# Expert item loop: token gather split into two separately signalled halves, with the gate transposes moved to another PSUM bank

A Trainium2 kernel in raw Bass, reviewed for correctness before it was run.

## The reference

~~~python
import math
import jax, jax.numpy as jnp
from jax import lax
import numpy as np
D_MODEL = 1024
BATCH = 1
SEQ = 256
DEPTH = 2
HEAD_DIM = 64
N_HEADS = D_MODEL // HEAD_DIM
N_HEADS_DIL = (3 * N_HEADS) // 4
N_HEADS_FOX = N_HEADS - N_HEADS_DIL
D_DIL = N_HEADS_DIL * HEAD_DIM
D_FOX = N_HEADS_FOX * HEAD_DIM
D_MIX = D_DIL + D_FOX
D_PROJ = 3 * D_DIL + 3 * D_FOX + N_HEADS_FOX
DILATED_PATTERNS = ((128, 1), (512, 4), (2048, 16))
BLOCK = 128
ROPE_THETA = 10000.0
N_EXPERTS = 16
N_GROUPS = 4
EXPERTS_PER_GROUP = N_EXPERTS // N_GROUPS
TOP_K = 2
D_FF_EXPERT = D_MODEL
DEEPNORM_ALPHA = (2.0 * DEPTH) ** 0.25
DEEPNORM_BETA = (8.0 * DEPTH) ** -0.25
LN_EPS = 1e-5
RMS_EPS = 1e-6
kernel_name = 'hymba_longnet_fox_grouped_moe_deepnorm'
def layer_norm(x, g, b):
    xf = x.astype(jnp.float32)
    mu = jnp.mean(xf, axis=-1, keepdims=True)
    var = jnp.mean(jnp.square(xf - mu), axis=-1, keepdims=True)
    return ((xf - mu) * lax.rsqrt(var + LN_EPS) * g + b).astype(x.dtype)
def rms_norm(x, g):
    xf = x.astype(jnp.float32)
    ms = jnp.mean(jnp.square(xf), axis=-1, keepdims=True)
    return (xf * lax.rsqrt(ms + RMS_EPS) * g).astype(x.dtype)
def rope(t, pos):
    half = HEAD_DIM // 2
    inv = ROPE_THETA ** (-jnp.arange(half, dtype=jnp.float32) / half)
    ang = pos[:, None] * inv[None, :]
    cos, sin = jnp.cos(ang), jnp.sin(ang)
    t1 = t[..., :half].astype(jnp.float32)
    t2 = t[..., half:].astype(jnp.float32)
    return jnp.concatenate([t1 * cos - t2 * sin, t2 * cos + t1 * sin], axis=-1).astype(t.dtype)
def dilated_branch(q, k, v, window, dil):
    B, H, S, hd = q.shape
    L = S // dil
    steps = window // dil
    nb = -(-L // BLOCK)
    Lp = nb * BLOCK
    def fold(t):
        t = t.reshape(B, H, L, dil, hd).transpose(0, 1, 3, 2, 4)
        t = jnp.pad(t, ((0, 0), (0, 0), (0, 0), (0, Lp - L), (0, 0)))
        return t.reshape(B, H, dil, nb, BLOCK, hd)
    def with_prev(t):
        prev = jnp.pad(t[:, :, :, :-1], ((0, 0), (0, 0), (0, 0), (1, 0), (0, 0), (0, 0)))
        return jnp.concatenate([prev, t], axis=4)
    qb = fold(q)
    kw = with_prev(fold(k))
    vw = with_prev(fold(v))
    s = jnp.einsum('bhrnqd,bhrnkd->bhrnqk', qb, kw).astype(jnp.float32) * (hd ** -0.5)
    qi = jnp.arange(BLOCK)[:, None]
    ki = jnp.arange(2 * BLOCK)[None, :]
    delta = BLOCK + qi - ki
    kidx = jnp.arange(nb)[:, None, None] * BLOCK - BLOCK + ki
    valid = (delta >= 0) & (delta <= steps) & (kidx >= 0)
    s = jnp.where(valid, s, -jnp.inf)
    m = jnp.max(s, axis=-1)
    p = jnp.exp(s - m[..., None])
    l = jnp.sum(p, axis=-1)
    o = jnp.einsum('bhrnqk,bhrnkd->bhrnqd', p.astype(v.dtype), vw).astype(jnp.float32) / l[..., None]
    def unfold(t):
        t = t.reshape((B, H, dil, Lp) + t.shape[5:])[:, :, :, :L]
        t = jnp.swapaxes(t, 2, 3)
        return t.reshape((B, H, S) + t.shape[4:])
    return unfold(o), unfold(m), unfold(l)
def dilated_attention(q, k, v):
    res = [dilated_branch(q, k, v, w, r) for (w, r) in DILATED_PATTERNS]
    o_all = jnp.stack([r_[0] for r_ in res])
    m_all = jnp.stack([r_[1] for r_ in res])
    l_all = jnp.stack([r_[2] for r_ in res])
    wts = l_all * jnp.exp(m_all - jnp.max(m_all, axis=0, keepdims=True))
    wts = wts / jnp.sum(wts, axis=0, keepdims=True)
    return jnp.sum(o_all * wts[..., None], axis=0).astype(q.dtype)
def forgetting_attention(q, k, v, logf):
    B, H, S, hd = q.shape
    nb = S // BLOCK
    c = jnp.cumsum(logf.astype(jnp.float32), axis=-1)
    qb = q.reshape(B, H, nb, BLOCK, hd).transpose(2, 0, 1, 3, 4)
    cq = c.reshape(B, H, nb, BLOCK).transpose(2, 0, 1, 3)
    kpos = jnp.arange(S)
    def block(args):
        q_i, c_i, i = args
        s = jnp.einsum('bhqd,bhkd->bhqk', q_i, k).astype(jnp.float32) * (hd ** -0.5)
        s = s + c_i[..., :, None] - c[:, :, None, :]
        qpos = i * BLOCK + jnp.arange(BLOCK)
        s = jnp.where(kpos[None, :] <= qpos[:, None], s, -jnp.inf)
        p = jax.nn.softmax(s, axis=-1)
        return jnp.einsum('bhqk,bhkd->bhqd', p.astype(v.dtype), v)
    o = lax.map(block, (qb, cq, jnp.arange(nb)))
    return o.transpose(1, 2, 0, 3, 4).reshape(B, H, S, hd)
def hybrid_mixer(h, w_in, b_forget, g_dil, g_fox, w_out):
    B, S, _ = h.shape
    z = h @ w_in
    cuts = np.cumsum([D_DIL, D_DIL, D_DIL, D_FOX, D_FOX, D_FOX]).tolist()
    qa, ka, va, qf, kf, vf, zf = jnp.split(z, cuts, axis=-1)
    def heads(t, n):
        return t.reshape(B, S, n, HEAD_DIM).transpose(0, 2, 1, 3)
    def merge(t):
        return t.transpose(0, 2, 1, 3).reshape(B, S, -1)
    pos = jnp.arange(S, dtype=jnp.float32)
    o_dil = dilated_attention(rope(heads(qa, N_HEADS_DIL), pos),
                              rope(heads(ka, N_HEADS_DIL), pos),
                              heads(va, N_HEADS_DIL))
    logf = jax.nn.log_sigmoid((zf + b_forget).astype(jnp.float32)).transpose(0, 2, 1)
    o_fox = forgetting_attention(heads(qf, N_HEADS_FOX), heads(kf, N_HEADS_FOX),
                                 heads(vf, N_HEADS_FOX), logf)
    y = jnp.concatenate([rms_norm(merge(o_dil), g_dil), rms_norm(merge(o_fox), g_fox)], axis=-1)
    return y @ w_out
def grouped_moe(h, w_router, b_router, w_gate, w_up, w_down):
    B, S, D = h.shape
    xt = h.reshape(-1, D)
    T = xt.shape[0]
    logits = (xt @ w_router).astype(jnp.float32) + b_router.astype(jnp.float32)
    probs = jax.nn.softmax(logits, axis=-1)
    grp = probs.reshape(T, N_GROUPS, EXPERTS_PER_GROUP)
    gscore = jnp.sum(lax.top_k(grp, TOP_K)[0], axis=-1)
    gsel = jnp.argmax(gscore, axis=-1)
    in_grp = jnp.take_along_axis(grp, gsel[:, None, None], axis=1)[:, 0]
    gv, gi = lax.top_k(in_grp, TOP_K)
    experts = gsel[:, None] * EXPERTS_PER_GROUP + gi
    gates = gv / jnp.sum(gv, axis=-1, keepdims=True)
    TK = T * TOP_K
    flat_e = experts.reshape(-1).astype(jnp.int32)
    flat_t = jnp.repeat(jnp.arange(T, dtype=jnp.int32), TOP_K)
    flat_g = gates.reshape(-1)
    order = jnp.argsort(flat_e, stable=True)
    se = flat_e[order]
    counts = jnp.bincount(flat_e, length=N_EXPERTS)
    pcounts = (counts + BLOCK - 1) // BLOCK * BLOCK
    pends = jnp.cumsum(pcounts)
    pstarts = pends - pcounts
    starts = jnp.cumsum(counts) - counts
    dest = pstarts[se] + (jnp.arange(TK) - starts[se])
    NB = -(-TK // BLOCK) + N_EXPERTS
    rows = NB * BLOCK
    row_tok = jnp.full((rows,), T, jnp.int32).at[dest].set(flat_t[order])
    row_gate = jnp.zeros((rows,), jnp.float32).at[dest].set(flat_g[order])
    blk_e = jnp.minimum(jnp.searchsorted(pends, jnp.arange(NB) * BLOCK, side='right'), N_EXPERTS - 1)
    xpad = jnp.concatenate([xt, jnp.zeros((1, D), xt.dtype)], axis=0)
    xb = xpad[row_tok].reshape(NB, BLOCK, D)
    def expert_block(args):
        xblk, e = args
        a = jax.nn.silu(xblk @ w_gate[e]) * (xblk @ w_up[e])
        return a @ w_down[e]
    yb = lax.map(expert_block, (xb, blk_e)).reshape(rows, D).astype(jnp.float32)
    out = jnp.zeros((T + 1, D), jnp.float32).at[row_tok].add(yb * row_gate[:, None])[:T]
    return out.reshape(B, S, D).astype(h.dtype)
def setup_inputs(seed: int = 0) -> dict:
    key = jax.random.key(seed)
    ks = jax.random.split(key, 16)
    f32 = jnp.float32
    def nrm(k, shape, scale):
        return jax.random.normal(k, shape, f32) * scale
    x = jax.random.normal(ks[0], (BATCH, SEQ, D_MODEL), f32)
    col_scale = jnp.concatenate([
        jnp.ones((2 * D_DIL,), f32), jnp.full((D_DIL,), DEEPNORM_BETA, f32),
        jnp.ones((2 * D_FOX,), f32), jnp.full((D_FOX,), DEEPNORM_BETA, f32),
        jnp.ones((N_HEADS_FOX,), f32)])
    w_in = nrm(ks[1], (DEPTH, D_MODEL, D_PROJ), D_MODEL ** -0.5) * col_scale
    b_forget = 3.0 + nrm(ks[2], (DEPTH, N_HEADS_FOX), 0.5)
    g_dil = 1.0 + nrm(ks[3], (DEPTH, D_DIL), 0.02)
    g_fox = 1.0 + nrm(ks[4], (DEPTH, D_FOX), 0.02)
    w_out = nrm(ks[5], (DEPTH, D_MIX, D_MODEL), D_MIX ** -0.5 * DEEPNORM_BETA)
    ln1_g = 1.0 + nrm(ks[6], (DEPTH, D_MODEL), 0.02)
    ln1_b = nrm(ks[7], (DEPTH, D_MODEL), 0.02)
    w_router = nrm(ks[8], (D_MODEL, N_EXPERTS), D_MODEL ** -0.5)
    b_router = nrm(ks[9], (N_EXPERTS,), 0.01)
    w_gate = nrm(ks[10], (DEPTH, N_EXPERTS, D_MODEL, D_FF_EXPERT), D_MODEL ** -0.5)
    w_up = nrm(ks[11], (DEPTH, N_EXPERTS, D_MODEL, D_FF_EXPERT), D_MODEL ** -0.5)
    w_down = nrm(ks[12], (DEPTH, N_EXPERTS, D_FF_EXPERT, D_MODEL), D_FF_EXPERT ** -0.5 * DEEPNORM_BETA)
    ln2_g = 1.0 + nrm(ks[13], (DEPTH, D_MODEL), 0.02)
    ln2_b = nrm(ks[14], (DEPTH, D_MODEL), 0.02)
    return {'x': x, 'w_in': w_in, 'b_forget': b_forget, 'g_dil': g_dil, 'g_fox': g_fox,
            'w_out': w_out, 'ln1_g': ln1_g, 'ln1_b': ln1_b, 'w_router': w_router,
            'b_router': b_router, 'w_gate': w_gate, 'w_up': w_up, 'w_down': w_down,
            'ln2_g': ln2_g, 'ln2_b': ln2_b}
def reference(x, w_in, b_forget, g_dil, g_fox, w_out, ln1_g, ln1_b, w_router,
              b_router, w_gate, w_up, w_down, ln2_g, ln2_b):
    h = x
    for l in range(DEPTH):
        y = hybrid_mixer(h, w_in[l], b_forget[l], g_dil[l], g_fox[l], w_out[l])
        h = layer_norm(DEEPNORM_ALPHA * h + y, ln1_g[l], ln1_b[l])
        y = grouped_moe(h, w_router, b_router, w_gate[l], w_up[l], w_down[l])
        h = layer_norm(DEEPNORM_ALPHA * h + y, ln2_g[l], ln2_b[l])
    return h
_drawn_inputs = setup_inputs
def setup_inputs(seed=0):
    import zlib
    import numpy as np
    out = dict(_drawn_inputs(seed))
    spreads = {}
    factors = {'g_fox': 3.08, 'g_dil': 3.034}
    for name, (base, spread) in spreads.items():
        noise = np.random.default_rng([zlib.crc32(name.encode()), seed]).standard_normal(out[name].shape)
        drawn = base * np.exp(spread * noise) if base else spread * noise
        out[name] = __import__('jax').numpy.asarray(drawn.astype(out[name].dtype))
    for name, factor in factors.items():
        out[name] = (out[name] * factor).astype(out[name].dtype)
    return out
~~~

## The kernel before

This version passed the check below.

Parts that the change does not touch are left out, as marked.

~~~python
from contextlib import ExitStack
import numpy as np
import concourse.bass as bass
from concourse import mybir
ALU = mybir.AluOpType
ACT = mybir.ActivationFunctionType
AX = mybir.AxisListType
F32 = mybir.dt.float32
I32 = mybir.dt.int32
P = 128
DEPTH, SEQ, D = 2, 256, 1024
HD = 64
N_DIL, N_FOX = 12, 4
HEADS = N_DIL + N_FOX
PAIRS = HEADS // 2
D_DIL, D_FOX = N_DIL * HD, N_FOX * HD
Q_DIL, K_DIL, V_DIL = 0, D_DIL, 2 * D_DIL
Q_FOX = 3 * D_DIL
K_FOX, V_FOX = Q_FOX + D_FOX, Q_FOX + 2 * D_FOX
ZF = V_FOX + D_FOX
TB = SEQ // P
KB = D // P
CH = 512
N_CH = ZF // CH
ROPE_CH = 2 * D_DIL // CH
NEXP, NGRP, EPG = 16, 4, 4
W = 64
MOST = NEXP + (2 * SEQ - 1) // (P + 1)
ITEMS = MOST + 1
SLOTS = 12
TURNS = NEXP + 1
ALPHA = (2.0 * DEPTH) ** 0.25
LN_EPS, RMS_EPS = 1e-5, 1e-6
INV_SCALE = 8.0
NEG = -1e30
SKEYS = P + SEQ
C_ID, C_AID = 0, P
C_TRI0, C_TRI1 = 2 * P, 2 * P + SEQ
C_MDIL = C_TRI1 + SEQ
C_MFOX = C_MDIL + SKEYS
C_COS = C_MFOX + SKEYS
C_IOTA = C_COS + TB * 2 * 32
C_PLACES = C_IOTA + SEQ
C_UP = C_PLACES + 3 * P
C_LO = C_UP + 8 * 16
C_L16 = C_LO + 8 * 16
C_END = C_L16 + NEXP * NEXP
def constants():
# ... lines 49 to 72 left out
    t[:, C_UP:C_UP + 128] = np.tile((i4[None] > i4[:, None]).astype(np.float32).ravel(), 8)
    t[:, C_LO:C_LO + 128] = np.tile((i4[None] < i4[:, None]).astype(np.float32).ravel(), 8)
# ... lines 75 to 81 left out
def build(nc, x, w_in, b_forget, g_dil, g_fox, w_out, ln1_g, ln1_b, w_router, b_router,
          w_gate, w_up, w_down, ln2_g, ln2_b, consts, out):
    with ExitStack() as ctx:
        def sb(name, shape, dt=F32):
            return ctx.enter_context(nc.sbuf_tensor(name, shape, dt))
        def sem(name):
            return ctx.enter_context(nc.semaphore(name))
# ... lines 89 to 143 left out
        lo = ctx.enter_context(nc.psum_tensor("lo", [P, 4, 512], F32))
        acc = ctx.enter_context(nc.psum_tensor("acc", [P, 4, 512], F32))
# ... lines 146 to 212 left out
        CONST_LOADS = 3
        SMALL = 4 * 16
        block = ctx.enter_context(nc.Block())
        @block.sync
        def _(sp):
# ... lines 218 to 231 left out
            sp.dma_start(h[:], x_v).then_inc(x_full, 16)
            def load_item(layer, expert, turn):
                for s in range(SLOTS):
                    k = 2 * (s % 4)
                    sp.wait_ge(ring_free[s], turn)
                    src = expert_v[s // 4][:, bass.ds(layer, 1), bass.ds(expert, 1), k:k + 2, :]
                    sp.dma_start(ring[:, s, :], src.rearrange("p l e k f -> p (l e k) f")).then_inc(ring_full[s], 16)
            with sp.Fori(0, DEPTH) as l:
                turn = sp.snap(l * TURNS + 1)
                for c in range(N_CH):
# ... lines 242 to 250 left out
                    for half in range(2):
                        s = 2 * c + half
                        sp.wait_ge(ring_free[s], turn)
                        src = w_in_v[:, bass.ds(l, 1), 4 * half:4 * half + 4, c * CH:(c + 1) * CH]
                        sp.dma_start(ring[:, s, :].rearrange("p (k n) -> p k n", k=4),
# ... lines 256 to 279 left out
        def _(pe):
            def turn_block(src, t):
                for b in range(2):
                    for i in range(4):
                        k = 4 * b + i
                        mm = nc.tensor.transpose(lo[:, 2 * t + b, i * P:(i + 1) * P], src[:, t, k * P:(k + 1) * P],
                                                 ident)
                    mm.then_inc(turned, 1)
            def seed(t):
                for half in range(2):
                    nc.tensor.matmul(acc[:, 2 * t + half, :], alpha_ident, h[:, t, half * 512:(half + 1) * 512],
                                     start=True, stop=False, skip_group_check=True)
            def turn_qk(l, p, release=None):
                if p >= 1:
                    pe.wait_ge(qkT_ready, l * PAIRS + p)
                cols = head_cols(2 * p)
                for i in range(4):
                    mm = nc.tensor.transpose(acc[:, 0, i * P:(i + 1) * P],
                                             z[:, i % 2, cols[i // 2]:cols[i // 2] + P], ident)
                    if release is not None and i == 0:
                        mm.then_inc(release, 1)
                mm.then_inc(qkT_done, 1)
            def scores(l, p):
                pe.wait_ge(qkT_ready, l * PAIRS + p + 1)
                for i in range(2):
# ... lines 305 to 310 left out
                    f = hd - N_DIL
                    mm = nc.tensor.matmul(lo[:, i, 0:P], qk[:, 0, :], qk[:, 2, :], start=True, stop=not fox,
                                          skip_group_check=True)
                    mm = nc.tensor.matmul(lo[:, i, P:SKEYS], qk[:, 1, :], qk[:, 2:4, :].rearrange("p a b -> p (a b)"),
                                          start=False, stop=not fox, skip_group_check=True)
                    if fox:
                        nc.tensor.matmul(lo[:, i, 0:P], decay[:, 0, f, :], tri0[:, 0:P], start=False, stop=False,
                                         skip_group_check=True)
                        nc.tensor.matmul(lo[:, i, P:SKEYS], decay[:, 0, f, :], tri0, start=False, stop=False,
                                         skip_group_check=True)
                        mm = nc.tensor.matmul(lo[:, i, 2 * P:SKEYS], decay[:, 1, f, :], tri1[:, P:SEQ], start=False,
                                              stop=True, skip_group_check=True)
                    mm.then_inc(scores_done, 1)
            def turn_probs(l, p):
                for i in range(2):
# ... lines 326 to 329 left out
                    for b in range(3):
                        mm = nc.tensor.transpose(lo[:, 2 + i, b * P:(b + 1) * P],
                                                 probs[:, hd % 4, b * P:(b + 1) * P], ident)
                    mm.then_inc(probsT_done, 1)
            def weigh_values(l, p):
                for i in range(2):
                    hd = 2 * p + i
                    v = head_cols(hd)[2]
                    pe.wait_ge(probsT_ready, l * HEADS + hd + 1)
                    if hd >= 2 and i == 0:
                        pe.wait_ge(mixed_done, l * HEADS + hd)
                    at = i * 2 * HD
                    nc.tensor.matmul(acc[:, 1, at:at + HD], probsT[:, i, 0:P], z[:, 0, v:v + HD],
                                     start=True, stop=True, skip_group_check=True)
                    nc.tensor.matmul(acc[:, 1, at + HD:at + 2 * HD], probsT[:, i, P:2 * P], z[:, 0, v:v + HD],
                                     start=False, stop=False, skip_group_check=True)
                    nc.tensor.matmul(acc[:, 1, at + HD:at + 2 * HD], probsT[:, i, 2 * P:3 * P], z[:, 1, v:v + HD],
                                     start=False, stop=True, skip_group_check=True).then_inc(pv_done, 1)
            def gather(turn, release=None):
                pe.wait_ge(place_ready, turn)
                for k in range(KB):
                    for t in range(TB):
                        mm = nc.tensor.matmul(lo[:, 2 + k // 4, (k % 4) * P:(k % 4 + 1) * P],
                                              h[:, t, k * P:(k + 1) * P], place_t[:, t],
                                              start=(k % 4 == 0 and t == 0), stop=(t == 1), skip_group_check=True)
                        if release is not None and k == 0 and t == 0:
                            mm.then_inc(release, 1)
                mm.then_inc(gathered, 1)
            def halves(bank, lhsT, s, kk, start, stop):
                for half in range(2):
                    at = kk * D + half * 512
                    mm = nc.tensor.matmul(lo[half * W:(half + 1) * W, bank, :], lhsT, ring[:, s, at:at + 512],
                                          start=start, stop=stop, skip_group_check=True)
                return mm
            def turn_gates():
                for t in range(TB):
                    mm = nc.tensor.transpose(lo[:, 2, t * P:(t + 1) * P], place_tg[:, t], ident)
                mm.then_inc(placeT_done, 1)
            def narrow_item(full, g, turn):
                for m, done in enumerate((gate_done, up_done)):
                    for s in range(4):
                        pe.wait_ge(ring_full[4 * m + s], full)
                        for kk in range(2):
                            k = 2 * s + kk
                            mm = halves(m, xg[:, k, 0:W], 4 * m + s, kk, k == 0, k == KB - 1)
                            if m == 1 and k == 0:
                                mm.then_inc(ring_free[3], 1)
                        mm.then_inc(done if s == 3 else ring_free[4 * m + s], 1)
                gather(turn + 1, ring_free[7])
                pe.wait_ge(act_ready, g + 1)
                for b in range(4):
                    mm = nc.tensor.transpose(lo[:, 1, b * P:(b + 1) * P], act[:, b * P:(b + 1) * P], ident)
                mm.then_inc(act_turned, 1)
                pe.wait_ge(xg_ready, turn + 1)
                turn_gates()
                pe.wait_ge(act_t_ready, g + 1)
                for s in range(4):
                    pe.wait_ge(ring_full[8 + s], full)
                    for kk in range(2):
                        f = 2 * s + kk
                        at = (f % 4) * P + (f // 4) * W
                        mm = halves(0, act_t[:, at:at + W], 8 + s, kk, f == 0, f == KB - 1)
                    mm.then_inc(down_done if s == 3 else ring_free[8 + s], 1)
                pe.wait_ge(placeT_ready, g + 1)
                pe.wait_ge(y_ready, g + 1)
                for t in range(TB):
                    for half in range(2):
                        r = slice(half * W, (half + 1) * W)
                        mm = nc.tensor.matmul(acc[:, 2 * t + half, :], place_gt[r, t * P:(t + 1) * P], y[r, 0:512],
                                              start=False, stop=True, skip_group_check=True)
                        if t == 0 and half == 0:
                            mm.then_inc(ring_free[11], 1)
                mm.then_inc(scattered, 1)
            def wide_product(bank, lhsT, s, kk, start, stop):
                for half in range(2):
                    at = kk * D + half * 512
                    mm = nc.tensor.matmul(lo[:, bank + half, :], lhsT, ring[:, s, at:at + 512],
                                          start=start, stop=stop, skip_group_check=True)
                    yield half, mm
            def wide_item(last, full, g, turn):
                for m, done in enumerate((gate_done, up_done)):
                    for s in range(4):
                        pe.wait_ge(ring_full[4 * m + s], full)
                        for kk in range(2):
                            k = 2 * s + kk
                            for half, mm in wide_product(2 * m, xg[:, k, :], 4 * m + s, kk, k == 0, k == KB - 1):
                                if last and m == 1 and k == 0 and half == 0:
                                    mm.then_inc(ring_free[3], 1)
                        if s == 3:
                            mm.then_inc(done, 1)
                        elif last:
                            mm.then_inc(ring_free[4 * m + s], 1)
                pe.wait_ge(act_ready, g + 1)
                for b in range(KB):
                    mm = nc.tensor.transpose(lo[:, b // 4, (b % 4) * P:(b % 4 + 1) * P], act[:, b * P:(b + 1) * P],
                                             ident)
                    if last and b == 0:
                        mm.then_inc(ring_free[7], 1)
                mm.then_inc(act_turned, 1)
                gather(turn + 1)
                pe.wait_ge(act_t_ready, g + 1)
                for s in range(4):
                    pe.wait_ge(ring_full[8 + s], full)
                    for kk in range(2):
                        f = 2 * s + kk
                        for half, mm in wide_product(0, act_t[:, f * P:(f + 1) * P], 8 + s, kk, f == 0, f == KB - 1):
                            pass
                    if s == 3:
                        mm.then_inc(down_done, 1)
                    elif last:
                        mm.then_inc(ring_free[8 + s], 1)
                    if s == 0:
                        pe.wait_ge(xg_ready, turn + 1)
                        turn_gates()
                pe.wait_ge(placeT_ready, g + 1)
                pe.wait_ge(y_ready, g + 1)
                for t in range(TB):
                    for half in range(2):
                        mm = nc.tensor.matmul(acc[:, 2 * t + half, :], place_gt[:, t * P:(t + 1) * P],
                                              y[:, half * 512:(half + 1) * 512],
                                              start=False, stop=True, skip_group_check=True)
                        if last and t == 0 and half == 0:
                            mm.then_inc(ring_free[11], 1)
                mm.then_inc(scattered, 1)
            def forget_gates(l):
                pe.wait_ge(small_full, l * SMALL + SMALL)
                for t in range(TB):
                    for k in range(KB):
                        mm = nc.tensor.matmul(acc[:, 1, t * N_FOX:(t + 1) * N_FOX], actT[:, k, t * P:(t + 1) * P],
                                              wf[:, k, :], start=(t == 0 and k == 0), stop=(k == KB - 1),
                                              skip_group_check=True)
                mm.then_inc(forget_z, 1)
            def project(l, c, t, ks, full):
                n = TB * c + t
                if ks[0] == 0:
                    if 2 <= n < 2 + TB * ROPE_CH:
                        pe.wait_ge(z_rope, l * TB * ROPE_CH + n - 1)
                    elif n >= 2:
                        pe.wait_ge(z_copied, l * TB * (N_CH - ROPE_CH) + n - 1 - TB * ROPE_CH)
                for k in ks:
                    if t == 0 and k % 4 == 0:
                        pe.wait_ge(ring_full[2 * c + k // 4], full)
                    mm = nc.tensor.matmul(acc[:, 2 + t, :], actT[:, k, t * P:(t + 1) * P],
                                          ring[:, 2 * c + k // 4, (k % 4) * CH:(k % 4 + 1) * CH],
                                          start=(k == 0), stop=(k == KB - 1), skip_group_check=True)
                    if t == 1 and k == 3:
                        mm.then_inc(ring_free[2 * c], 1)
                    if t == 0 and k == 0 and c >= 1:
                        mm.then_inc(ring_free[2 * c - 1], 1)
                    if k == KB - 1:
                        mm.then_inc(z_done, 1)
            def sum_decay(l):
                pe.wait_ge(decay_ready, l + 1)
                nc.tensor.matmul(acc[:, 1, 0:N_FOX], tri0[:, 0:P], fg[:, 5, 0, :], start=True, stop=True,
                                 skip_group_check=True)
                nc.tensor.matmul(acc[:, 1, N_FOX:2 * N_FOX], ones, fg[:, 5, 0, :], start=False, stop=False,
                                 skip_group_check=True)
                nc.tensor.matmul(acc[:, 1, N_FOX:2 * N_FOX], tri0[:, 0:P], fg[:, 5, 1, :], start=False, stop=True,
                                 skip_group_check=True).then_inc(cum_done, 1)
            pe.wait_ge(ident_full, 16)
            with pe.Fori(0, DEPTH) as l:
# ... lines 491 to 495 left out
                pe.wait_ge(actT_act, l * 10 + 4)
                full = pe.snap(l * (16 * TURNS) + 16)
                for c in range(4):
                    for t in range(TB):
                        project(l, c, t, range(KB), full)
                    if c == 0:
                        forget_gates(l)
                pe.wait_ge(const_full, 16 * CONST_LOADS)
                sum_decay(l)
                halves_of = [(c, t, ks) for c in (4, 5) for t in range(TB) for ks in (range(4), range(4, 8))]
                copied = l * TB * (N_CH - ROPE_CH)
                pe.wait_ge(z_rotated, (l + 1) * TB * ROPE_CH)
                pe.wait_ge(cum_read, l + 1)
                turn_qk(l, 0)
                for p in range(PAIRS + 1):
                    if p < 7:
                        project(l, *halves_of[p], full)
                    if p == 6:
# ... lines 514 to 516 left out
                        pe.wait_ge(z_copied, copied + 6)
                        turn_qk(l, 6, ring_free[2 * N_CH - 1])
                    if p < PAIRS:
                        scores(l, p)
                    if p + 1 < PAIRS and p != 5:
                        turn_qk(l, p + 1)
                    if p >= 1 and p != 6:
                        pe.wait_ge(z_copied, copied + (2 if p <= 4 else 4))
                        turn_probs(l, p - 1)
                        weigh_values(l, p - 1)
# ... lines 527 to 533 left out
                for t in range(TB):
                    pe.wait_ge(actT_dve, l * 2 + t + 1)
                    for k in range(KB):
                        if k == 4:
                            pe.wait_ge(actT_act, l * 10 + 4 + t + 1)
                        for half in range(2):
                            mm = nc.tensor.matmul(acc[:, 2 * t + half, :], actT[:, k, t * P:(t + 1) * P],
                                                  wout[:, k, half * 512:(half + 1) * 512],
                                                  start=False, stop=(k == KB - 1), skip_group_check=True)
                    mm.then_inc(proj_done, 1)
                for t in range(TB):
                    pe.wait_ge(h_ready, 4 * l + 3 + t)
                    turn_block(h, t)
                for t in range(TB):
                    pe.wait_ge(actT_act, l * 10 + 8 + 2 * t)
                    for k in range(KB):
                        mm = nc.tensor.matmul(lo[:, 0, t * NEXP:(t + 1) * NEXP], actT[:, k, t * P:(t + 1) * P],
                                              wr[:, k, :], start=(t == 0 and k == 0), stop=(k == KB - 1),
                                              skip_group_check=True)
                mm.then_inc(logits_done, 1)
                seed(0)
                seed(1)
                pe.wait_ge(sel_ready, l + 1)
                nc.tensor.matmul(lo[:, 1, 0:NEXP], tri0[:, 0:P], sel[:, 0, :], start=True, stop=True,
                                 skip_group_check=True)
                for at, mats in ((NEXP, (ones, tri0[:, 0:P])), (2 * NEXP, (ones, ones))):
                    for t in range(TB):
                        mm = nc.tensor.matmul(lo[:, 1, at:at + NEXP], mats[t], sel[:, t, :], start=False,
                                              stop=(t == 1), skip_group_check=True)
                mm.then_inc(ranks_done, 1)
                turn0 = pe.snap(start + l + 1)
                gather(turn0)
                pe.wait_ge(plan_ready, l + 2)
                n = pe.value_load(n_i[0:1, bass.ds(l, 1)], min_val=NEXP, max_val=MOST)
                with pe.Fori(0, n) as j:
                    g = pe.snap(start + j)
                    turn = pe.snap(turn0 + j)
                    expert = pe.value_load(expert_i[0:1, bass.ds(l * ITEMS + j, 1)], min_val=0, max_val=NEXP - 1)
                    kind = pe.value_load(kind_i[0:1, bass.ds(l * ITEMS + j, 1)], min_val=0, max_val=2)
                    last = pe.value_load(last_i[0:1, bass.ds(l * ITEMS + j, 1)], min_val=0, max_val=1)
                    full = pe.snap(l * (16 * TURNS) + expert * 16 + 32)
                    pe.wait_ge(xg_ready, turn)
                    with pe.If(kind < 1):
                        narrow_item(full, g, turn)
                    with pe.Else():
                        with pe.If(last > 0):
                            wide_item(True, full, g, turn)
                        with pe.Else():
                            wide_item(False, full, g, turn)
        @block.scalar
        def _(a):
# ... lines 585 to 590 left out
            def copy_turned(l, use, banks):
                for b in banks:
                    a.wait_ge(turned, 12 * l + 4 * use + b + 1)
                    t, ks = b // 2, slice(4 * (b % 2), 4 * (b % 2) + 4)
                    nc.scalar.copy(actT[:, ks, t * P:(t + 1) * P], lo[:, b, :].rearrange("p (k s) -> p k s", k=4)
                                   ).then_inc(actT_act, 1)
            def copy_z(l, n):
# ... lines 598 to 631 left out
            with a.Fori(0, DEPTH) as l:
# ... lines 633 to 642 left out
                for p in range(PAIRS + 1):
                    if p in (1, 3, 5):
                        copy_z(l, 8 + p // 2)
                    if p == 6:
                        divide(l, 5)
                        copy_z(l, 11)
                        copy_qk(l, 6)
                    if p + 1 < PAIRS and p != 5:
                        copy_qk(l, p + 1)
                    if p < PAIRS:
                        exponentials(l, p)
                    if p >= 1 and p != 6:
                        divide(l, p - 1)
                    if p == 7:
# ... lines 657 to 666 left out
                    a.wait_ge(turned, 12 * l + 4 + 2 * t + 2)
                    for i in range(4):
                        op = nc.scalar.mul(actT[:, 4 + i, t * P:(t + 1) * P], lo[:, 2 * t + 1, i * P:(i + 1) * P],
                                           gmix[:, 4 + i:5 + i])
                    op.then_inc(actT_act, 1)
                roots(l, 0)
                copy_turned(l, 2, range(4))
                a.wait_ge(shifted, l + 1)
                nc.scalar.activation(rt[:, 1], rt[:, 0], ACT.Exp).then_inc(router_exp, 1)
                a.wait_ge(gathered, a.snap(start + l + 1))
                for b in range(2):
                    op = nc.scalar.copy(xg[:, 4 * b:4 * b + 4, :], lo[:, 2 + b, :].rearrange("p (k s) -> p k s", k=4))
                op.then_inc(xg_ready, 1)
                a.wait_ge(plan_ready, l + 2)
                a.sem_inc(passed, 1)
                n = a.value_load(n_i[0:1, bass.ds(l, 1)], min_val=NEXP, max_val=MOST)
                with a.Fori(0, n) as j:
                    g = a.snap(start + j)
                    kind = a.value_load(kind_i[0:1, bass.ds(l * ITEMS + j, 1)], min_val=0, max_val=2)
                    with a.If(kind < 1):
# ... lines 687 to 701 left out
        def _(v):
            DVE_STEPS = 77
# ... lines 704 to 709 left out
            def layer_norm(l, which, t):
# ... lines 711 to 714 left out
                step(nc.vector.bn_aggr(mv[:, t, :], stats[:, t].rearrange("p a b -> p (a b)")))
                nc.vector.tensor_scalar(lnt[:, 0, t:t + 1], mv[:, t, 1:2], LN_EPS, None, ALU.add).then_inc(var_ready, 1)
                v.wait_ge(ln_full, 64 * l + 32 * (which + 1))
                nc.vector.scalar_tensor_tensor(out=h[:, t, :], in0=acc_tok[:, t, :], scalar=mv[:, t, 0:1],
# ... lines 719 to 723 left out
            def mask(l, p):
                for i in range(2):
# ... lines 726 to 729 left out
                    if hd < N_DIL:
                        op = nc.vector.tensor_tensor(masked[:, i, :], lo[:, i, 0:SKEYS],
                                                     cst[:, C_MDIL:C_MDIL + SKEYS], ALU.add)
                    else:
                        f = hd - N_DIL
                        for t, (c0, c1) in enumerate(((0, P), (P, SKEYS))):
# ... lines 736 to 740 left out
                    step(nc.vector.tensor_reduce(row_max[:, i, 1:2], masked[:, i, P:SKEYS], AX.X, ALU.max))
                    nc.vector.tensor_scalar(neg_max[:, hd % 4, :], row_max[:, i, :], -1 / INV_SCALE, None,
                                            ALU.mult).then_inc(masked_ready, 1)
            def copy_probs(l, p):
# ... lines 745 to 762 left out
            def place_tokens(expert, kind):
                for t in range(TB):
                    op = nc.vector.tensor_scalar(place_t[:, t], places[:, bass.ds(kind * P, P)],
                                                 rank_tab[:, t, bass.ds(expert, 1)], None, ALU.is_equal)
                op.then_inc(place_ready, 1)
            def place_gates(expert, kind):
                for t in range(TB):
                    nc.vector.tensor_scalar(place_tg[:, t], places[:, bass.ds(kind * P, P)],
                                            rank_tab[:, t, bass.ds(expert, 1)], gate_tab[:, t, bass.ds(expert, 1)],
                                            ALU.is_equal, ALU.mult)
            def copy_gathered(turn):
                v.wait_ge(gathered, turn + 1)
                for b in range(2):
                    op = nc.vector.tensor_copy(xg[:, 4 * b:4 * b + 4, :],
                                               lo[:, 2 + b, :].rearrange("p (k s) -> p k s", k=4))
                op.then_inc(xg_ready, 1)
            def copy_gates(g):
                v.wait_ge(placeT_done, g + 1)
                nc.vector.tensor_copy(place_gt, lo[:, 2, 0:SEQ]).then_inc(placeT_ready, 1)
            nc.vector.memset(startf[:], 0.0)
            nc.vector.memset(wide[:], 0.0)
            nc.vector.memset(start_i[:], 0)
            nc.vector.memset(itab[:], 0.0).then_inc(plan_ready, 1)
            v.wait_ge(x_full, 16)
            nc.vector.memset(nsub[:, 0], 0.0).then_inc(h_ready, 1)
            nc.vector.memset(nsub[:, 1], 0.0).then_inc(h_ready, 1)
            with v.Fori(0, DEPTH) as l:
                base[0] = v.snap(l * DVE_STEPS)
                v.wait_ge(plan_ready, l + 1)
                start = v.value_load(start_i[0:1, bass.ds(l, 1)], min_val=0, max_val=MOST * DEPTH)
# ... lines 793 to 821 left out
                step(nc.vector.tensor_tensor(fg[:, 6], fg[:, 1], fg[:, 4], ALU.add))
                step(nc.vector.tensor_scalar(fg[:, 5], fg[:, 6], INV_SCALE, None, ALU.mult))
                for t in range(TB):
                    for f in range(N_FOX):
                        op = nc.vector.tensor_scalar(decay[:, t, f, :], ones, fg[:, 5, t, f:f + 1], None, ALU.mult)
                op.then_inc(decay_ready, 1)
                v.wait_ge(cum_done, l + 1)
                nc.vector.tensor_copy(fg[:, 0].rearrange("p t n -> p (t n)"), acc[:, 1, 0:TB * N_FOX]
                                      ).then_inc(cum_read, 1)
                for p in range(PAIRS + 1):
                    if p == 6:
                        copy_probs(l, 5)
                    if p < PAIRS:
                        mask(l, p)
                    if p >= 1 and p != 6:
                        copy_probs(l, p - 1)
                v.wait_ge(ssq_done, 4 * l + 4)
# ... lines 839 to 843 left out
                v.wait_ge(rms_ready, l + 1)
                nc.vector.tensor_scalar(mixed[:, 0, 0:D_DIL], mixed[:, 0, 0:D_DIL], rms[:, 2, 0, 0:1], None, ALU.mult)
                nc.vector.tensor_scalar(mixed[:, 0, D_DIL:D], mixed[:, 0, D_DIL:D], rms[:, 2, 0, 1:2], None,
                                        ALU.mult).then_inc(normed0, 1)
# ... lines 848 to 874 left out
                ranks(r8[:, 1], r8[:, 0], 2)
                step(nc.vector.tensor_scalar(r8[:, 2], r8[:, 1], 0.5, None, ALU.is_lt))
                chosen = r8[:, 2].unsqueeze(2).to_broadcast([P, 8, 4])
                nc.vector.scalar_tensor_tensor(out=sel[:].rearrange("p t (g i) -> p (t g) i", i=4),
# ... lines 879 to 889 left out
                step(nc.vector.tensor_tensor(rank_tab[:],
                                             lo[:, 1, 0:TB * NEXP].rearrange("p (t e) -> p t e", t=TB), sel[:],
                                             ALU.mult))
                turn0 = v.snap(start + l + 1)
                for t in range(TB):
                    nc.vector.tensor_scalar(place_t[:, t, 0:W], iota[:, 0:W], rank_tab[:, t, 0:1], None, ALU.is_equal)
                for t in range(TB):
                    op = nc.vector.tensor_scalar(place_t[:, t, W:P], iota[:, 0:W], wide_shift[:],
                                                 rank_tab[:, t, 0:1], ALU.add, ALU.is_equal)
                op.then_inc(place_ready, 1)
                count = lo[:, 1, 2 * NEXP:3 * NEXP]
                nc.vector.tensor_scalar(wide[:, 0:NEXP], count, W + 0.5, None, ALU.is_gt)
                step(nc.vector.tensor_scalar(nsub[:, 0], count, P + 0.5, 1.0, ALU.is_gt, ALU.add))
                step(nc.vector.tensor_tensor(kind_step[:, 0], wide[:, 1:NEXP + 1], wide[:, 0:NEXP], ALU.subtract))
# ... lines 904 to 921 left out
                own = l * ITEMS
                nc.vector.tensor_scalar(expert_i[:, bass.ds(own, ITEMS)], itab[:, 0], NEXP - 1.0, None, ALU.min)
                nc.vector.tensor_scalar(kind_i[:, bass.ds(own, ITEMS)], itab[:, 3], -1.0, 0.0, ALU.add, ALU.max)
                nc.vector.tensor_copy(last_i[:, bass.ds(own, ITEMS)], itab[:, 2])
                nc.vector.tensor_copy(n_i[:, bass.ds(l, 1)], nsub[:, 1, NEXP - 1:NEXP])
                step(nc.vector.tensor_tensor(startf[:, bass.ds(l + 1, 1)], startf[:, bass.ds(l, 1)],
                                             nsub[:, 1, NEXP - 1:NEXP], ALU.add))
                nc.vector.tensor_copy(start_i[:, bass.ds(l + 1, 1)], startf[:, bass.ds(l + 1, 1)]
                                      ).then_inc(plan_ready, 1)
                v.wait_ge(plan_ready, l + 2)
                v.wait_ge(gathered, turn0)
                v.sem_inc(passed, 1)
                n = v.value_load(n_i[0:1, bass.ds(l, 1)], min_val=NEXP, max_val=MOST)
                with v.Fori(0, n) as j:
                    g = v.snap(start + j)
                    turn = v.snap(turn0 + j)
                    at = v.snap(l * ITEMS + j)
                    kind = v.value_load(kind_i[0:1, bass.ds(at, 1)], min_val=0, max_val=2)
                    place_gates(v.value_load(expert_i[0:1, bass.ds(at, 1)], min_val=0, max_val=NEXP - 1), kind)
                    place_tokens(v.value_load(expert_i[0:1, bass.ds(at + 1, 1)], min_val=0, max_val=NEXP - 1),
                                 v.value_load(kind_i[0:1, bass.ds(at + 1, 1)], min_val=0, max_val=2))
                    v.wait_ge(up_done, g + 1)
                    v.wait_ge(silu_done, g + 1)
                    v.sem_inc(passed, 1)
                    with v.If(kind < 1):
                        nc.vector.tensor_tensor(act[:, 0:512], lo[:, 1, :], silu[:, 0:512], ALU.mult
                                                ).then_inc(act_ready, 1)
                        copy_gathered(turn)
                        copy_gates(g)
                        v.wait_ge(down_done, g + 1)
                        nc.vector.tensor_copy(y[:, 0:512], lo[:, 0, :]).then_inc(y_ready, 1)
                    with v.Else():
                        for half in range(2):
                            at = slice(half * 512, (half + 1) * 512)
                            op = nc.vector.tensor_tensor(act[:, at], lo[:, 2 + half, :], silu[:, at], ALU.mult)
                        op.then_inc(act_ready, 1)
                        copy_gathered(turn)
                        copy_gates(g)
                        v.wait_ge(down_done, g + 1)
                        for half in range(2):
                            op = nc.vector.tensor_copy(y[:, half * 512:(half + 1) * 512], lo[:, half, :])
                        op.then_inc(y_ready, 1)
                v.wait_ge(scattered, start + n)
                for t in range(TB):
                    layer_norm(l, 1, t)
            assert steps[0] == DVE_STEPS, steps[0]
_INS = ['x', 'w_in', 'b_forget', 'g_dil', 'g_fox', 'w_out', 'ln1_g', 'ln1_b', 'w_router', 'b_router',
        'w_gate', 'w_up', 'w_down', 'ln2_g', 'ln2_b']
def kernel(**inputs):
    import numpy as _np
    import concourse.bacc as _bacc
    from concourse import mybir as _mybir
# ... lines 974 to 976 left out
    for name in _INS + ['consts']:
        a = constants() if name == 'consts' else _np.ascontiguousarray(inputs[name])
        arrays[f"in_{name}_dram"] = a
        args.append(nc.dram_tensor(f"in_{name}_dram", a.shape, _mybir.dt.from_np(a.dtype), kind="ExternalInput").ap())
    args.append(nc.dram_tensor("out_dram", (1, SEQ, D), F32, kind="ExternalOutput").ap())
# ... lines 982 to 985 left out
~~~

## The change

The gather of the next item's tokens is split by PSUM bank, and `gathered` now counts two per gather. The Vector engine can then copy the first half of `xg` while the down product runs. The second half is gathered after the down product, filling the time the Tensor engine would spend waiting for `y`. The gate transposes move to `lo` bank 3, so they need no round trip through `xg_ready`.

~~~diff
--- before.py
+++ after.py
@@ -344,27 +344,27 @@
                     nc.tensor.matmul(acc[:, 1, at + HD:at + 2 * HD], probsT[:, i, P:2 * P], z[:, 0, v:v + HD],
                                      start=False, stop=False, skip_group_check=True)
                     nc.tensor.matmul(acc[:, 1, at + HD:at + 2 * HD], probsT[:, i, 2 * P:3 * P], z[:, 1, v:v + HD],
                                      start=False, stop=True, skip_group_check=True).then_inc(pv_done, 1)
-            def gather(turn, release=None):
-                pe.wait_ge(place_ready, turn)
-                for k in range(KB):
+            def gather(ks, release=None):
+                for k in ks:
                     for t in range(TB):
                         mm = nc.tensor.matmul(lo[:, 2 + k // 4, (k % 4) * P:(k % 4 + 1) * P],
                                               h[:, t, k * P:(k + 1) * P], place_t[:, t],
                                               start=(k % 4 == 0 and t == 0), stop=(t == 1), skip_group_check=True)
-                        if release is not None and k == 0 and t == 0:
+                        if release is not None and k == ks[0] and t == 0:
                             mm.then_inc(release, 1)
-                mm.then_inc(gathered, 1)
+                    if k % 4 == 3:
+                        mm.then_inc(gathered, 1)
             def halves(bank, lhsT, s, kk, start, stop):
                 for half in range(2):
                     at = kk * D + half * 512
                     mm = nc.tensor.matmul(lo[half * W:(half + 1) * W, bank, :], lhsT, ring[:, s, at:at + 512],
                                           start=start, stop=stop, skip_group_check=True)
                 return mm
             def turn_gates():
                 for t in range(TB):
-                    mm = nc.tensor.transpose(lo[:, 2, t * P:(t + 1) * P], place_tg[:, t], ident)
+                    mm = nc.tensor.transpose(lo[:, 3, t * P:(t + 1) * P], place_tg[:, t], ident)
                 mm.then_inc(placeT_done, 1)
             def narrow_item(full, g, turn):
                 for m, done in enumerate((gate_done, up_done)):
                     for s in range(4):
@@ -374,15 +374,16 @@
                             mm = halves(m, xg[:, k, 0:W], 4 * m + s, kk, k == 0, k == KB - 1)
                             if m == 1 and k == 0:
                                 mm.then_inc(ring_free[3], 1)
                         mm.then_inc(done if s == 3 else ring_free[4 * m + s], 1)
-                gather(turn + 1, ring_free[7])
+                pe.wait_ge(place_ready, turn + 1)
+                gather(range(3), ring_free[7])
                 pe.wait_ge(act_ready, g + 1)
                 for b in range(4):
                     mm = nc.tensor.transpose(lo[:, 1, b * P:(b + 1) * P], act[:, b * P:(b + 1) * P], ident)
                 mm.then_inc(act_turned, 1)
-                pe.wait_ge(xg_ready, turn + 1)
                 turn_gates()
+                gather(range(3, 4))
                 pe.wait_ge(act_t_ready, g + 1)
                 for s in range(4):
                     pe.wait_ge(ring_full[8 + s], full)
                     for kk in range(2):
@@ -390,16 +391,15 @@
                         at = (f % 4) * P + (f // 4) * W
                         mm = halves(0, act_t[:, at:at + W], 8 + s, kk, f == 0, f == KB - 1)
                     mm.then_inc(down_done if s == 3 else ring_free[8 + s], 1)
                 pe.wait_ge(placeT_ready, g + 1)
+                gather(range(4, KB), ring_free[11])
                 pe.wait_ge(y_ready, g + 1)
                 for t in range(TB):
                     for half in range(2):
                         r = slice(half * W, (half + 1) * W)
                         mm = nc.tensor.matmul(acc[:, 2 * t + half, :], place_gt[r, t * P:(t + 1) * P], y[r, 0:512],
                                               start=False, stop=True, skip_group_check=True)
-                        if t == 0 and half == 0:
-                            mm.then_inc(ring_free[11], 1)
                 mm.then_inc(scattered, 1)
             def wide_product(bank, lhsT, s, kk, start, stop):
                 for half in range(2):
                     at = kk * D + half * 512
@@ -425,9 +425,11 @@
                                              ident)
                     if last and b == 0:
                         mm.then_inc(ring_free[7], 1)
                 mm.then_inc(act_turned, 1)
-                gather(turn + 1)
+                turn_gates()
+                pe.wait_ge(place_ready, turn + 1)
+                gather(range(4))
                 pe.wait_ge(act_t_ready, g + 1)
                 for s in range(4):
                     pe.wait_ge(ring_full[8 + s], full)
                     for kk in range(2):
@@ -437,20 +439,16 @@
                     if s == 3:
                         mm.then_inc(down_done, 1)
                     elif last:
                         mm.then_inc(ring_free[8 + s], 1)
-                    if s == 0:
-                        pe.wait_ge(xg_ready, turn + 1)
-                        turn_gates()
                 pe.wait_ge(placeT_ready, g + 1)
+                gather(range(4, KB), ring_free[11] if last else None)
                 pe.wait_ge(y_ready, g + 1)
                 for t in range(TB):
                     for half in range(2):
                         mm = nc.tensor.matmul(acc[:, 2 * t + half, :], place_gt[:, t * P:(t + 1) * P],
                                               y[:, half * 512:(half + 1) * 512],
                                               start=False, stop=True, skip_group_check=True)
-                        if last and t == 0 and half == 0:
-                            mm.then_inc(ring_free[11], 1)
                 mm.then_inc(scattered, 1)
             def forget_gates(l):
                 pe.wait_ge(small_full, l * SMALL + SMALL)
                 for t in range(TB):
@@ -561,9 +559,10 @@
                         mm = nc.tensor.matmul(lo[:, 1, at:at + NEXP], mats[t], sel[:, t, :], start=False,
                                               stop=(t == 1), skip_group_check=True)
                 mm.then_inc(ranks_done, 1)
                 turn0 = pe.snap(start + l + 1)
-                gather(turn0)
+                pe.wait_ge(place_ready, turn0)
+                gather(range(KB))
                 pe.wait_ge(plan_ready, l + 2)
                 n = pe.value_load(n_i[0:1, bass.ds(l, 1)], min_val=NEXP, max_val=MOST)
                 with pe.Fori(0, n) as j:
                     g = pe.snap(start + j)
@@ -672,9 +671,9 @@
                 roots(l, 0)
                 copy_turned(l, 2, range(4))
                 a.wait_ge(shifted, l + 1)
                 nc.scalar.activation(rt[:, 1], rt[:, 0], ACT.Exp).then_inc(router_exp, 1)
-                a.wait_ge(gathered, a.snap(start + l + 1))
+                a.wait_ge(gathered, a.snap(2 * start + 2 * l + 2))
                 for b in range(2):
                     op = nc.scalar.copy(xg[:, 4 * b:4 * b + 4, :], lo[:, 2 + b, :].rearrange("p (k s) -> p k s", k=4))
                 op.then_inc(xg_ready, 1)
                 a.wait_ge(plan_ready, l + 2)
@@ -769,17 +768,17 @@
                 for t in range(TB):
                     nc.vector.tensor_scalar(place_tg[:, t], places[:, bass.ds(kind * P, P)],
                                             rank_tab[:, t, bass.ds(expert, 1)], gate_tab[:, t, bass.ds(expert, 1)],
                                             ALU.is_equal, ALU.mult)
-            def copy_gathered(turn):
-                v.wait_ge(gathered, turn + 1)
-                for b in range(2):
-                    op = nc.vector.tensor_copy(xg[:, 4 * b:4 * b + 4, :],
-                                               lo[:, 2 + b, :].rearrange("p (k s) -> p k s", k=4))
-                op.then_inc(xg_ready, 1)
+            def copy_gathered(turn, half):
+                v.wait_ge(gathered, turn * 2 + half + 1)
+                op = nc.vector.tensor_copy(xg[:, 4 * half:4 * half + 4, :],
+                                           lo[:, 2 + half, :].rearrange("p (k s) -> p k s", k=4))
+                if half == 1:
+                    op.then_inc(xg_ready, 1)
             def copy_gates(g):
                 v.wait_ge(placeT_done, g + 1)
-                nc.vector.tensor_copy(place_gt, lo[:, 2, 0:SEQ]).then_inc(placeT_ready, 1)
+                nc.vector.tensor_copy(place_gt, lo[:, 3, 0:SEQ]).then_inc(placeT_ready, 1)
             nc.vector.memset(startf[:], 0.0)
             nc.vector.memset(wide[:], 0.0)
             nc.vector.memset(start_i[:], 0)
             nc.vector.memset(itab[:], 0.0).then_inc(plan_ready, 1)
@@ -928,9 +927,9 @@
                                              nsub[:, 1, NEXP - 1:NEXP], ALU.add))
                 nc.vector.tensor_copy(start_i[:, bass.ds(l + 1, 1)], startf[:, bass.ds(l + 1, 1)]
                                       ).then_inc(plan_ready, 1)
                 v.wait_ge(plan_ready, l + 2)
-                v.wait_ge(gathered, turn0)
+                v.wait_ge(gathered, turn0 * 2)
                 v.sem_inc(passed, 1)
                 n = v.value_load(n_i[0:1, bass.ds(l, 1)], min_val=NEXP, max_val=MOST)
                 with v.Fori(0, n) as j:
                     g = v.snap(start + j)
@@ -945,23 +944,25 @@
                     v.sem_inc(passed, 1)
                     with v.If(kind < 1):
                         nc.vector.tensor_tensor(act[:, 0:512], lo[:, 1, :], silu[:, 0:512], ALU.mult
                                                 ).then_inc(act_ready, 1)
-                        copy_gathered(turn)
                         copy_gates(g)
+                        copy_gathered(turn, 0)
                         v.wait_ge(down_done, g + 1)
                         nc.vector.tensor_copy(y[:, 0:512], lo[:, 0, :]).then_inc(y_ready, 1)
+                        copy_gathered(turn, 1)
                     with v.Else():
                         for half in range(2):
                             at = slice(half * 512, (half + 1) * 512)
                             op = nc.vector.tensor_tensor(act[:, at], lo[:, 2 + half, :], silu[:, at], ALU.mult)
                         op.then_inc(act_ready, 1)
-                        copy_gathered(turn)
                         copy_gates(g)
+                        copy_gathered(turn, 0)
                         v.wait_ge(down_done, g + 1)
                         for half in range(2):
                             op = nc.vector.tensor_copy(y[:, half * 512:(half + 1) * 512], lo[:, half, :])
                         op.then_inc(y_ready, 1)
+                        copy_gathered(turn, 1)
                 v.wait_ge(scattered, start + n)
                 for t in range(TB):
                     layer_norm(l, 1, t)
             assert steps[0] == DVE_STEPS, steps[0]
~~~

## The check

The check is the build for the chip, then a run in the instruction-level simulator with its race detector on. The run must end, and the outputs must be finite and agree with the reference within bounds. The ways it can end:

A. it passes
B. a data race: two accesses to the same memory (SBUF, PSUM or DRAM) that nothing orders, a PSUM bank conflict among them
C. a semaphore race: a wait that different increments can meet, or an increment or clear that is not ordered with a wait and can change what the wait sees
D. deadlock or hang: instructions wait on each other for ever, whether the build finds the cycle, the simulator stops, or the run times out
E. NaN or inf turns up in an output or on the way
F. wrong values: finite, but they differ from the reference by more than the check allows
G. a read of memory that was never written or still holds another tile's data, or an access out of bounds
H. the build refuses the kernel: no space, an operand or instruction that the hardware rules do not allow, or a check of the builder such as low-precision accumulation
I. the chip stops the program with an error

## The review, before the run

**Counts of `gathered`.** Each full gather now increments at k=3 and k=7.
- At layer start, 2·(turn0−1) has accumulated. `gather(range(KB))` brings it to 2·turn0 = 2·start+2l+2, which is the scalar wait. Vector waits for `turn0 * 2`.
- An item's gather brings it to 2·turn+1 and 2·turn+2, matching `turn * 2 + half + 1`.
- With n0 items in layer 0, the total is 2(1+n0). The layer 1 gather gives 2(n0+2), and turn0 there is n0+2.
- All increments come from one engine in order, and nothing clears the semaphore.
- `xg_ready` still gets one per item, on half 1 only. `placeT_done` and `place_ready` are unchanged.

**Bank 2, narrow item.** This is the place that deserves the least trust, because the gather is interrupted between k=2 and k=3.
- The k=0 matmul has `start` and clears the written-bits of the whole bank. The Trainium skill's "PSUM — Partial Sum Buffer" page describes this clearing.
- The intervening transposes write bank 1 (`act`) and bank 3 (gates), never bank 2.
- So k=3, t=0 finds clear bits in columns 384–511 and overwrites. t=1 then adds.
- The copy waits for 2·turn+1. The next write to bank 2 is in the next item, behind `pe.wait_ge(xg_ready, turn)`.

**Bank 3.**
- Before `turn_gates`, the last reader is the previous item's half-1 copy (ordered by `xg_ready`). In a wide item it is the `act` multiply, ordered by `act_ready` on its second half.
- `copy_gates` reads columns 0:256, both written by the transposes.
- `gather(range(4, KB))` overwrites the bank only after `pe.wait_ge(placeT_ready, g + 1)`. k=4 has `start`.
- The half-1 copy then waits for 2·turn+2.

**Banks 0 and 1.** Down writes them after `act_t_ready`, and Vector copies `y` after `down_done`. The next item's gate product follows `xg_ready`, which comes after the `y` copy in Vector order. No engine reads a bank that PE is writing.

**Removed `xg_ready` wait before `turn_gates`.** It had ordered the `place_tg` write. `act_ready` now does this, since the multiply follows `place_gates` on Vector. In the narrow item `place_ready` does so too. Overwriting `place_tg` waits for `placeT_done` in `copy_gates`.

**SBUF reuse.**
- `xg` is overwritten after `up_done`.
- `place_t` is rewritten only after Vector has waited for the whole gather, in the half-1 copy or, before a layer's first item, in the wait for `turn0 * 2`.
- `place_gt` for item g+1 waits for `placeT_done` g+2, which PE issues after scatter g. `y` is protected in the same way by `down_done`.
- `h` is rewritten after `scattered`, which follows every gather.

**Ring release.** `ring_free[11]` moves to gather k=4, t=0, after the last read of slot 11. Matmuls complete in program order (the skill's "TensorE: Matmul & The Clock Gate" page). `ring_free[7]` was already released this way. Each slot is still released once per last item, with `None` for a wide item that is not last. No matmul carries two increments: the release sits on t=0 and `gathered` on t=1.

**Deadlock.**
- Vector: act, wait `placeT_done`, wait half 0, wait `down_done`, copy `y`, wait half 1.
- PE: act transposes, gates, half 0, down, wait `placeT_ready`, half 1, wait `y_ready`, scatter.
- Apart from `ring_full`, which the weight loads raise, every PE wait in an item is met by a Vector or Scalar operation that needs only earlier PE work. Half 1 does not need `y`, so there is no cycle. `place_ready` for turn+1 is raised before Vector waits for `up_done`.

**Layer boundary.** The last item also gathers and copies once. PE no longer waits for that copy in the item. The next layer's transposes into `lo` wait on `h_ready`, as the visible mixer code does before `turn_block`. Layer norm comes after the half-1 copy on Vector. The layer-start lines are not shown.

**Build.** `turn * 2` and `2 * start` are expressions of a kind already in use (`expert * 16`, `4 * l`). Shapes match: a [P,4,128] target against a 512-column bank. `DVE_STEPS` is unaffected, since the moved copies do not use `step`.

**Numerics.** The products and their order of addition are the same.

The remaining risk is an unseen use of `gathered` in the omitted lines, or a shortage of registers.

A 0.91, B 0.03, C 0.01, D 0.02, E 0.005, F 0.01, G 0.005, H 0.01, I 0.00

Forecast: A

## The result

The version passed the check.

## Why

The version passed. What follows explains the order by reading the code. No try with a part left out is shown, so each slip below is reasoned and marked "not run".

**The interrupted gather in bank 2.** In a narrow item, `gather(range(3), ring_free[7])` runs first. The `act` transposes and `turn_gates()` follow, and then `gather(range(3, 4))`. In bank 2 only k=0, t=0 carries `start`, through `start=(k % 4 == 0 and t == 0)`. The transposes in between write `lo[:, 1, ...]` and `lo[:, 3, ...]`. Bank 2 is therefore untouched until k=3 overwrites its own columns 384 to 511 and adds the second token block. Had `turn_gates` stayed in bank 2, it would have replaced columns 0 to 255, which hold k=0 and k=1 (not run).

**Two tenants of bank 3.** The gate transposes use columns 0 to 255, and then k=4 to 7 of the gather use the whole bank. Tensor passes `pe.wait_ge(placeT_ready, g + 1)` before `gather(range(4, KB), ...)`, and that increment sits on the Vector copy of `lo[:, 3, 0:SEQ]`. Issuing the second half before this wait would let the gather write the bank while Vector reads it (not run).

Before the transposes, the last reader of bank 3 has finished. In a narrow item that reader is the previous half-1 copy, or Scalar's layer-start copy; both come before the `xg_ready` count awaited at the top of the trip. In a wide item it is the second multiply, which carries `act_ready`.

**The count.** Each gather now adds two to `gathered`. In layer 0, `start` and `l` are 0, so Scalar waits for 2. Trip j has turn 1+j, and Vector waits for 2j+3 and then 2j+4, exactly the values its two halves produce. After n0 items the total is 2n0+2. The layer 1 gather brings it to 2n0+4, which is `2 * start + 2 * l + 2` with `start` = n0.

The old Scalar wait, `start + l + 1`, would have passed at 1 in layer 0, with k=4 to 7 still being written to bank 3. In layer 1 it would have been met before that layer's gather began (not run).

**The dropped `xg_ready` wait.** It kept the transposes, then in bank 2, from overwriting that bank before Vector had copied the gather out of it; with the transposes in bank 3 that job falls away. It also came after the `place_tg` write, but `pe.wait_ge(act_ready, g + 1)` stood before the transposes in the earlier version too and still orders that write, because Vector issues `place_gates` before the multiply that raises `act_ready`. Reuse is safe because `copy_gates` waits for `placeT_done` before the next trip rewrites `place_tg`.

**No cycle.** In Tensor's code, `gather(range(4, KB), ...)` stands after the `placeT_ready` wait and before the `y_ready` wait. In Vector's code, `copy_gates(g)` stands before `copy_gathered(turn, 1)`. So at the `placeT_ready` wait Tensor needs a copy that Vector reaches without needing half 1.

If `copy_gathered(turn, 1)` stood before `copy_gates(g)`, Vector would wait there for half 1, with `copy_gates` behind it. Tensor would stand at the `placeT_ready` wait, with half 1 behind that. Each would wait for the other for ever (not run).

**Ring slot 11.** The release sits on k=4, t=0 of the gather, after the last down matmul in Tensor's program order. It no longer waits for `y`, and no later matmul of the item reads the slot.

**Not settled.** One pass does not show which kinds of item, and in which sequence, the run's routing produced. Nor does it show whether the change made the kernel faster.

## On a chip

A chip run was not shown. `place_tg` is written by Vector instructions that carry no increment, and it is covered by increments on later Vector instructions: `act_ready`, and in a narrow item `place_ready` as well. The Trainium skill's "VectorE: DVE Perf Modes" page measures that back-to-back Vector instructions without a semaphore can read stale data, and it does not say whether a later instruction's increment covers an earlier one's write, so that stays open, as does speed.

## The review in hindsight

The review was right, and the step that decided it was following bank 2 and bank 3 through one narrow item matmul by matmul. It found that "the intervening transposes write bank 1 (`act`) and bank 3 (gates), never bank 2". It then found that bank 3 passes from the gate transposes to the gather behind the `placeT_ready` wait.

It also asked what orders `place_tg` once the `xg_ready` wait is gone, and rightly named `act_ready`. The `gathered` arithmetic was carried across the layer boundary with n0 items, where an old threshold would have passed early.

At least two sentences are looser than the code. "`act_ready` now does this" suggests a new guard, but the `act_ready` wait stood before the gate transposes in the earlier version too. "`ring_free[7]` was already released this way" holds for the narrow item. The wide item releases that slot on its first `act` transpose. Nothing depended on either.

## What to carry to other kernels

When one semaphore increment per operation becomes two, rework every wait on that semaphore on every engine, and check the values again after the inner loop's last trip and at the start of the next outer trip. When an accumulation is split so that other matmuls run in between, list the PSUM bank of each intervening write, because a `start` clears the written-bits of a whole bank, in the quadrants it writes, and not only of its own columns. When a wait is removed, list every buffer it ordered, and name the line that now orders each one.
